# A change to a kernel

A Trainium2 kernel in Tile for eight cores. Each change is traced through the code before it is run; then its result is given, and at the end why.

## The inputs

From the reference program:

~~~python
D_MODEL = 2048
BATCH = 1
SEQ = 512
DEPTH = 1
CHUNK = 64
W_A = D_MODEL // 2
W_B = D_MODEL // 2
D_MIX = W_A + W_B
H_A = 8
D_K = W_A // H_A
D_V = W_A // H_A
CONV_WIDTH = 31
N_IN = 4 * W_A + 3 * W_B
EPS = 1e-6
LB_FLOOR = 1e-30
kernel_name = "hgrn2_conformer_hybrid_trunk"
_drawn_inputs = setup_float32
def setup_float32(seed: int = 0) -> dict:
    key = jax.random.key(0)
    ks = jax.random.split(key, 12)
    f32 = jnp.float32
    x = jax.random.normal(ks[0], (BATCH, SEQ, D_MODEL), f32)
    pre_norm_g = 1.0 + 0.05 * jax.random.normal(ks[1], (DEPTH, D_MODEL), f32)
    post_norm_g = 1.0 + 0.05 * jax.random.normal(ks[2], (DEPTH, D_MODEL), f32)
    w_in = jax.random.normal(ks[3], (DEPTH, D_MODEL, N_IN), f32) * D_MODEL ** -0.5
    lb_logits = 0.5 * jax.random.normal(ks[4], (DEPTH, W_A), f32)
    hg_norm_g = 1.0 + 0.05 * jax.random.normal(ks[5], (DEPTH, D_V), f32)
    dw_kernel = jax.random.normal(ks[6], (DEPTH, CONV_WIDTH, W_B), f32) * CONV_WIDTH ** -0.5
    dw_bias = 0.02 * jax.random.normal(ks[7], (DEPTH, W_B), f32)
    conv_ln_g = 1.0 + 0.05 * jax.random.normal(ks[8], (DEPTH, W_B), f32)
    conv_ln_b = 0.02 * jax.random.normal(ks[9], (DEPTH, W_B), f32)
    w_out = jax.random.normal(ks[10], (DEPTH, D_MIX, D_MODEL), f32) * D_MIX ** -0.5
    return {"x": x, "pre_norm_g": pre_norm_g, "post_norm_g": post_norm_g, "w_in": w_in,
            "lb_logits": lb_logits, "hg_norm_g": hg_norm_g, "dw_kernel": dw_kernel,
            "dw_bias": dw_bias, "conv_ln_g": conv_ln_g, "conv_ln_b": conv_ln_b, "w_out": w_out}
def setup_float32(seed=0):
    import zlib
    import numpy as np
    out = dict(_drawn_inputs(seed))
    spreads = {}
    factors = {'dw_bias': 3.836, 'conv_ln_g': 2.777, 'conv_ln_b': 7.651}
    for name, (base, spread) in spreads.items():
        noise = np.random.default_rng([zlib.crc32(name.encode()), seed]).standard_normal(out[name].shape)
        drawn = base * np.exp(spread * noise) if base else spread * noise
        out[name] = __import__('jax').numpy.asarray(drawn.astype(out[name].dtype))
    for name, factor in factors.items():
        out[name] = (out[name] * factor).astype(out[name].dtype)
    return out
def setup_inputs():
    return {k: jnp.asarray(v).astype(jnp.bfloat16) for k, v in setup_float32(0).items()}
~~~

## The kernel

This version passes the check below.

~~~python
import numpy as np
import ml_dtypes
import concourse.bass as bass
import concourse.tile as tile
from concourse import mybir
from concourse.libnrt import CoreAddress, get_dma_mask_from_physical
from concourse.replica_groups import logical_to_physical_core_id
F32 = mybir.dt.float32
BF = mybir.dt.bfloat16
U16 = mybir.dt.uint16
ALU = mybir.AluOpType
ACT = mybir.ActivationFunctionType
AX = mybir.AxisListType
P = 128
T = 512
D = 2048
KT = D // P
NTT = T // P
DS = D // 8
TAPS = 31
EPS = 1e-6
LB_FLOOR = 1e-30
LEVELS = [1, 2, 4, 8, 16, 32, 64]
GROUPS = [list(range(8))]
G_Q, G_F, G_V, G_GA, G_U, G_UG, G_GB = range(7)
R_LB, R_HG, R_DB, R_LG, R_LBI, R_DW, R_ALL = 0, 1, 2, 3, 4, 5, 36
NTB = 8
AW = T + 4 * (NTB - 1)
def input_shard_spec():
    ax = ("core_a", "core_b", "hbm")
    return {
        "lb_logits": (None, ax),
        "dw_kernel": (None, None, ax),
        "dw_bias": (None, ax),
        "conv_ln_g": (None, ax),
        "conv_ln_b": (None, ax),
        "post_norm_g": (None, ax),
        "w_out": (None, None, ax),
    }
C_MASK, C_ONE2, C_I4, C_ALL = 0, 448, 456, 488
def _const_tables():
    s = np.arange(P)[:, None]
    ident = np.eye(P, dtype=np.float32)
    masks = []
    for m in LEVELS:
        nb = P // (2 * m)
        t = np.concatenate([np.arange(j * 2 * m + m, j * 2 * m + 2 * m) for j in range(nb)])[None, :]
        masks.append(((s // (2 * m)) == (t // (2 * m))) & ((s % (2 * m)) < m))
    masks = np.concatenate(masks, axis=1).astype(np.float32)
    one2 = np.zeros((P, 8), np.float32)
    one2[:, 0] = 1.0
    one2[:, 3] = 1.0
    one2[:, 4] = 1.0 / P
    i4 = np.tile(np.eye(32, dtype=np.float32), (4, 1))
    cb = np.concatenate([masks, one2, i4], axis=1).astype(ml_dtypes.bfloat16)
    return ident.astype(ml_dtypes.bfloat16), cb
def kernel(tc: tile.TileContext, ins: dict, outs: list) -> None:
    nc = tc.nc
    out = outs[0]
    x = ins["x"][0]
    w_in = ins["w_in"][0]
    w_out = ins["w_out"][0]
    pid = nc.partition_id()
    id_np, cb_np = _const_tables()
    id_d = nc.inline_tensor(id_np, name="idtab")
    cb_d = nc.inline_tensor(cb_np, name="cbtab")
    ET = mybir.EngineType
    from contextlib import ExitStack
    with ExitStack() as es:
        const = es.enter_context(tc.sbuf_pool(name="const", bufs=1))
        big = es.enter_context(tc.sbuf_pool(name="big", bufs=1))
        wk = es.enter_context(tc.sbuf_pool(name="wk", bufs=2))
        pp = es.enter_context(tc.psum_pool(name="pp", bufs=1))
        pt = es.enter_context(tc.psum_pool(name="pt", bufs=3))
        py = es.enter_context(tc.psum_pool(name="py", bufs=4))
        es.enter_context(tc.manual_schedule(
            engines={ET.PE, ET.DVE, ET.Activation, ET.Pool, ET.SP}))
        V, A, G, PE = nc.vector, nc.scalar, nc.gpsimd, nc.tensor
        wg = {g: big.tile([P, KT, P], BF, name=f"w{g}") for g in range(7)}
        wo = big.tile([P, KT, DS], BF, name="wo")
        ident_t = const.tile([P, P], BF, name="ident")
        ident = ident_t[:]
        gvec = const.tile([KT, P], BF, name="gvec")
        vec = const.tile([R_ALL, P], BF, name="vec")
        cb = const.tile([P, C_ALL], BF, name="cb")
        gpost = const.tile([P, DS], BF, name="gpost")
        def load_w(g, k0_=0, k1_=KT):
            nc.sync.dma_start(
                out=wg[g][:, k0_:k1_, :],
                in_=w_in[k0_ * P:k1_ * P, bass.ds(pid * P + g * 1024, P)].rearrange("(k p) n -> p k n", p=P))
        xf = big.tile([P, NTT, D], BF, name="xf")
        def xs(i):
            return xf[:, i, bass.ds(pid * DS, DS)]
        for c in range(4):
            nc.sync.dma_start(out=xf[:, :, c * T:(c + 1) * T], in_=x[:, c * T:(c + 1) * T].rearrange("(i p) n -> p i n", p=P))
            load_w(G_F, 4 * c, 4 * c + 4)
        load_w(G_UG, 0, 4)
        load_w(G_UG, 4, 8)
        nc.sync.dma_start(out=cb[:], in_=cb_d[:, :])
        load_w(G_UG, 8, 12)
        load_w(G_UG, 12, 16)
        A.preload_act_table_set("sigmoid_and_others")
        A.dma_start(out=ident, in_=id_d[:, :])
        G.dma_start(out=gvec[:], in_=ins["pre_norm_g"].rearrange("a (k p) -> (a k) p", p=P))
        A.dma_start(out=vec[R_LB:R_LB + 1, :], in_=ins["lb_logits"][:, :])
        A.dma_start(out=vec[R_DW:R_DW + TAPS, :], in_=ins["dw_kernel"][0])
        A.dma_start(out=vec[R_HG:R_HG + 1, :], in_=ins["hg_norm_g"][:, :])
        A.dma_start(out=vec[R_LBI:R_LBI + 1, :], in_=ins["conv_ln_b"][:, :])
        G.dma_start(out=vec[R_DB:R_DB + 1, :], in_=ins["dw_bias"][:, :])
        G.dma_start(out=vec[R_LG:R_LG + 1, :], in_=ins["conv_ln_g"][:, :])
        def load_rest():
            for k in range(0, KT, 4):
                load_w(G_U, k, k + 4)
            for g in (G_Q, G_V, G_GA, G_GB):
                load_w(g)
            nc.sync.dma_start(out=wo[:], in_=w_out.rearrange("(k p) n -> p k n", p=P))
            nc.sync.dma_start(out=gpost[:], in_=ins["post_norm_g"][:, :].to_broadcast([P, DS]))
        ones = const.tile([P, P], BF, name="ones")
        V.memset(ones[:], 1.0)
        negh = const.tile([P, 4], F32, name="negh")
        G.memset(negh[:], -0.5)
        epst = const.tile([P, 1], F32, name="epst")
        G.memset(epst[:], EPS)
        euler = const.tile([P, 1], F32, name="euler")
        G.memset(euler[:], float(np.e))
        wps = pp.tile([P, T], F32, name="wps", tag="pp")
        for r in range(32):
            PE.matmul(wps[:, 0:P], lhsT=ones[:], rhs=ones[:], start=True, stop=True)
        hTk = [big.tile([P, T], BF, name=f"hT{k}") for k in range(KT)]
        ssall = big.tile([P, 8, NTT], F32, name="ssall")
        shall = big.tile([P, 8, 2 * NTT], F32, name="shall")
        mxa = [big.tile([P, 8, 256], BF, name=f"mxa{h}") for h in range(2)]
        mxb = [big.tile([P, 8, 256], BF, name=f"mxb{h}") for h in range(2)]
        ssq = [big.tile([P, 8], F32, name=f"ssq{i}") for i in range(NTT)]
        fin = [big.tile([P, 8, DS], BF, name=f"fin{i}") for i in range(NTT)]
        cc = es.enter_context(tc.collective(
            replica_groups=GROUPS, shared_outs=[t[:] for t in [ssall, shall] + mxa + mxb + ssq + fin], sems=16))
        sem_i = [0]
        def gather(dst, src, pattern):
            s_ = cc.sems[sem_i[0]]
            sem_i[0] += 1
            inc = cc.remote_dma_broadcast_einops(dst[:], src, remote_sem=s_, repeat=pattern)
            cc.wait_inc(s_, inc, acquire=[dst[:]])
        gt = const.tile([P, KT], F32, name="gt")
        vt = const.tile([P, R_ALL], F32, name="vt")
        vtb = const.tile([P, TAPS], BF, name="vtb")
        lbt = const.tile([P, 6], F32, name="lbt")
        lg = vt[:, R_LB:R_LB + 1]
        oml = lbt[:, 4:5]
        lbf = lbt[:, 5:6]
        kbs = [big.tile([P, T], BF, name=f"kb{li}") for li in range(7)]
        st = wk.tile([P, NTT], F32, name="st", bufs=1)
        rs = wk.tile([P, NTT], F32, name="rs", bufs=1)
        rv = wk.tile([P, NTT], F32, name="rv", bufs=1)
        def hT(k):
            return hTk[k][:]
        def clear_kb(lo, hi):
            for li in range(lo, hi):
                G.memset(kbs[li][:], 0.0)
        apad = big.tile([P, AW + 4], BF, name="apad")
        G.memset(apad[:, 0:TAPS - 1], 0.0)
        G.memset(apad[:, T + TAPS - 1:], 0.0)
        wsh = const.tile([P, 4, NTB], BF, name="wsh")
        G.memset(wsh[:], 0.0)
        clear_kb(0, 7)
        gps = pt.tile([P, KT], BF, name="gps", tag="pt")
        PE.transpose(gps[:], gvec[:], ident_t[0:KT, 0:KT])
        V.tensor_copy(gt[:], gps[:])
        fps = py.tile([P, T], F32, name="fps", tag="py")
        js = wk.tile([P, NTT, DS], BF, name="js", bufs=1)
        def pair_in(h):
            for k in (2 * h, 2 * h + 1):
                pool, tag = ((pt, "pt"), (pp, "pp"))[k % 4 == 3]
                ps = pool.tile([P, T], BF, name="tp", tag=tag)
                for i in range(NTT):
                    PE.transpose(ps[:, i * P:(i + 1) * P], xf[:, i, k * P:(k + 1) * P], ident)
                if k % 2 == 0:
                    V.tensor_scalar(hTk[k][:], ps[:], gt[:, k:k + 1], None, ALU.mult)
                else:
                    A.mul(hTk[k][:], ps[:], gt[:, k:k + 1])
        def pair_f(h):
            for k in (2 * h, 2 * h + 1):
                PE.matmul(fps[:], lhsT=wg[G_F][:, k, :], rhs=hT(k), start=(k == 0), stop=(k == KT - 1))
        def squares():
            for i in range(NTT):
                if i % 2 == 0:
                    A.activation(js[:, i, :], xs(i), ACT.Square, accum_out=st[:, i:i + 1])
                else:
                    V.scalar_tensor_tensor(js[:, i, :], xs(i), 1.0, xs(i), ALU.mult, ALU.mult,
                                           accum_out=st[:, i:i + 1])
            gather(ssall, st[:], "R p f -> S p R f")
            G.memset(wg[G_U][:, :, 0:1], 0.0)
            load_rest()
        erep = const.tile([P, 4, 4, 32], BF, name="erep")
        def constants1():
            vps = pt.tile([P, R_ALL], BF, name="vps", tag="pt")
            PE.transpose(vps[:], vec[:], ident_t[0:R_ALL, 0:R_ALL])
            V.tensor_copy(vt[:], vps[:])
            V.tensor_copy(vtb[:], vps[:, R_DW:R_ALL])
            V.tensor_tensor(out=lbt[:, 0:1], in0=lg, in1=lg, op=ALU.max)
            V.tensor_tensor(out=lbt[:, 0:1], in0=lg, in1=lbt[:, 0:1], op=ALU.subtract)
            G.tensor_tensor(out=lbt[:, 1:2], in0=euler[:], in1=lbt[:, 0:1], op=ALU.pow)
            V.tensor_copy(erep[:], ident.rearrange("p (g c) -> p g c", g=4).unsqueeze(2).to_broadcast([P, 4, 4, 32]))
        def constants2():
            tps = pt.tile([P, 4, TAPS], F32, name="tps", tag="pt")
            for g in range(4):
                PE.matmul(tps[:, g, :], lhsT=erep[:, g, :, :].rearrange("p j c -> p (j c)"),
                          rhs=vtb[:], start=True, stop=True)
            for j in range(4):
                nb = len(range(j, TAPS, 4))
                V.tensor_copy(wsh[32 * j:32 * j + 32, :, 0:nb], tps[32 * j:32 * j + 32, :, j::4])
            V.reciprocal(lbt[:, 2:3], lbt[:, 1:2])
            V.tensor_tensor(out=lbt[:, 1:2], in0=lbt[:, 1:2], in1=lbt[:, 2:3], op=ALU.mult)
            V.tensor_tensor(out=lbt[:, 3:4], in0=lbt[:, 1:2], in1=lbt[:, 1:2], op=ALU.subtract)
            V.tensor_scalar(oml, lbt[:, 3:4], -1.0, 1.0, ALU.mult, ALU.add)
            V.tensor_scalar(lbf, lbt[:, 3:4], LB_FLOOR, None, ALU.max)
        pair_in(0)
        pair_in(1)
        for h in range(6):
            pair_f(h)
            if h == 1:
                constants1()
            if h + 2 < 6:
                pair_in(h + 2)
        pair_in(6)
        pair_in(7)
        squares()
        maskx = big.tile([P, 7, NTT, 64], BF, name="maskx")
        A.copy(maskx[:], cb[:, C_MASK:C_MASK + 448].rearrange("p (l j) -> p l j", l=7)
                      .unsqueeze(2).to_broadcast([P, 7, NTT, 64]))
        pair_f(6)
        pair_f(7)
        def project(g, pool, tag):
            ps = pool.tile([P, T], F32, name="pj", tag=tag)
            for k in range(KT):
                PE.matmul(ps[:], lhsT=wg[g][:, k, :], rhs=hT(k), start=(k == 0), stop=(k == KT - 1))
            return ps
        V.tensor_reduce(rv[:], ssall[:].rearrange("p r f -> p f r"), axis=AX.X, op=ALU.add)
        V.tensor_scalar(rv[:], rv[:], 1.0 / D, EPS, ALU.mult, ALU.add)
        G.tensor_tensor(out=rs[:], in0=rv[:], in1=negh[:], op=ALU.pow)
        dgr = wk.tile([P, NTT, P], BF, name="dgr", bufs=1)
        for i in range(NTT):
            V.tensor_scalar(dgr[:, i, :], ident, rs[:, i:i + 1], None, ALU.mult)
        constants2()
        ugps = py.tile([P, T], F32, name="ugps", tag="py")
        for k in range(12):
            PE.matmul(ugps[:], lhsT=wg[G_UG][:, k, :], rhs=hT(k), start=(k == 0), stop=False)
        rps = pt.tile([P, T], F32, name="rps", tag="pt")
        for i in range(NTT):
            PE.matmul(rps[:, i * P:(i + 1) * P], lhsT=ones[:], rhs=dgr[:, i, :], start=True, stop=True)
        rsb = wk.tile([P, T], F32, name="rsb", bufs=1)
        V.tensor_copy(rsb[:], rps[:])
        zf = wk.tile([P, T], F32, name="zf", bufs=1)
        wd = big.tile([P, 4, NTB, 32], BF, name="wd")
        for g in range(4):
            G.tensor_tensor(
                out=wd[:, g, :, :], in0=cb[:, C_I4:C_I4 + 32].unsqueeze(1).to_broadcast([P, NTB, 32]),
                in1=wsh[:, g, :].unsqueeze(2).to_broadcast([P, NTB, 32]), op=ALU.mult)
        sf = wk.tile([P, T], F32, name="sf", bufs=1)
        snf = wk.tile([P, T], F32, name="snf", bufs=1)
        Km = wk.tile([P, T], F32, name="Km", bufs=1)
        f = wk.tile([P, T], F32, name="f", bufs=1)
        k0 = wk.tile([P, T], BF, name="k0", bufs=1)
        for k in range(12, KT):
            PE.matmul(ugps[:], lhsT=wg[G_UG][:, k, :], rhs=hT(k), start=False, stop=(k == KT - 1))
        sug = wk.tile([P, T], F32, name="sug", bufs=1)
        tots = [f]
        def key_level(li):
            m = LEVELS[li]
            nb = T // (2 * m)
            tv = tots[-1][:].rearrange("p (b two) -> p b two", two=2)
            kv = Km[:].rearrange("p (b two m) -> p b two m", two=2, m=m)
            kbv = kbs[li][:].rearrange("p (b two m) -> p b two m", two=2, m=m)
            G.tensor_copy(kbv[:, :, 0, :], kv[:, :, 0, :])
            ntot = wk.tile([P, nb], F32, name=f"tot{li}", bufs=1)
            V.tensor_tensor(out=ntot[:], in0=tv[:, :, 0], in1=tv[:, :, 1], op=ALU.mult)
            V.tensor_tensor(out=kv[:, :, 0, :], in0=kv[:, :, 0, :],
                            in1=tv[:, :, 1:2].to_broadcast([P, nb, m]), op=ALU.mult)
            tots.append(ntot)
        V.tensor_tensor(out=zf[:], in0=fps[:], in1=rsb[:], op=ALU.mult)
        A.activation(snf[:], zf[:], ACT.Sigmoid, scale=-1.0)
        A.activation(sf[:], zf[:], ACT.Sigmoid)
        V.tensor_tensor(out=sug[:], in0=ugps[:], in1=rsb[:], op=ALU.mult)
        A.activation(sug[:], sug[:], ACT.Sigmoid)
        V.tensor_scalar(Km[:], snf[:], oml, None, ALU.mult)
        V.tensor_scalar(f[:], sf[:], oml, lbf, ALU.mult, ALU.add)
        A.copy(k0[:], Km[:])
        key_level(0)
        V.tensor_tensor(out=sug[:], in0=sug[:], in1=rsb[:], op=ALU.mult)
        key_level(1)
        ps = project(G_U, pp, "pp")
        V.tensor_tensor(out=apad[:, TAPS - 1:T + TAPS - 1], in0=ps[:], in1=sug[:], op=ALU.mult)
        key_level(2)
        acv = big.tile([P, 4, AW], BF, name="acv")
        for j in range(4):
            for g in range(4):
                o_, i_ = acv[32 * j:32 * j + 32, g, :], apad[32 * g:32 * g + 32, j:j + AW]
                if g == 3:
                    A.copy(o_, i_)
                elif g == 2:
                    G.tensor_copy(o_, i_)
                else:
                    V.tensor_copy(o_, i_)
        key_level(3)
        qps = project(G_Q, py, "py")
        cps = py.tile([P, T], F32, name="cps", tag="py")
        for b in range(NTB):
            for g in range(4):
                PE.matmul(cps[32 * g:32 * g + 32, :], lhsT=wd[:, g, b, :], rhs=acv[:, g, 4 * b:4 * b + T],
                          start=(b == 0), stop=(b == NTB - 1))
        scale = float(P) ** -0.5
        q0 = wk.tile([P, T], BF, name="q0", bufs=1)
        Qm = wk.tile([P, T], F32, name="Qm", bufs=1)
        V.scalar_tensor_tensor(q0[:], qps[:], scale, rsb[:], ALU.mult, ALU.mult)
        V.tensor_tensor(out=Qm[:], in0=q0[:], in1=f[:], op=ALU.mult)
        key_level(4)
        yb = big.tile([P, T], BF, name="yb")
        ysq = wk.tile([P, T], BF, name="ysq", bufs=1)
        shl = big.tile([P, 2, NTT], F32, name="shl")
        S = big.tile([P, T], BF, name="S")
        vps4 = pp.tile([P, NTT, P], F32, name="vps4", tag="pp")
        def values(n0, n1):
            for n in range(n0, n1):
                i, k = divmod(n, KT)
                PE.matmul(vps4[:, i, :], lhsT=hT(k)[:, i * P:(i + 1) * P], rhs=wg[G_V][:, k, :],
                          start=(k == 0), stop=(k == KT - 1))
        def merge(li, lps):
            m = LEVELS[li]
            sv = S[:].rearrange("p (b two m) -> p b two m", two=2, m=m)
            mk = maskx[:, li, :, :].rearrange("p c j -> p (c j)").bitcast(U16).rearrange("p (b m) -> p b m", m=m)
            V.copy_predicated(sv[:, :, 1, :], mk,
                              lps[:].rearrange("p c j -> p (c j)").rearrange("p (b m) -> p b m", m=m))
        gbps = py.tile([P, T], F32, name="gbps", tag="py")
        def gate(ps, g, k0_, k1_):
            for k in range(k0_, k1_):
                PE.matmul(ps[:], lhsT=wg[g][:, k, :], rhs=hT(k), start=(k == 0), stop=(k == KT - 1))
        def fill(li):
            values(min(16 * li, 64), min(16 * li + 16, 64))
            gate(gbps, G_GB, *((0, 0), (0, 0), (0, 0), (0, 0), (0, 5), (5, 10), (10, 14))[li])
        kf = wk.tile([P, T], BF, name="kf", bufs=1)
        qf = wk.tile([P, T], BF, name="qf", bufs=1)
        vsb = big.tile([P, NTT, P], BF, name="vsb")
        kn = wk.tile([P, 3, P], BF, name="kn", bufs=1)
        ybt = wk.tile([P, NTT, P], BF, name="ybt", bufs=1)
        st1 = wk.tile([P, 3, P], F32, name="st1", bufs=1)
        stb = wk.tile([P, 3, P], BF, name="stb", bufs=1)
        lv = wk.tile([P, 6, NTT], F32, name="lv", bufs=1)
        ynt = wk.tile([P, NTT, P], BF, name="ynt", bufs=1)
        yn = wk.tile([P, T], BF, name="yn", bufs=1)
        sy = wk.tile([P, T], BF, name="sy", bufs=1)
        prev = None
        for li, m in enumerate(LEVELS):
            nb = T // (2 * m)
            qv = Qm[:].rearrange("p (b two m) -> p b two m", two=2, m=m)
            tv = tots[li][:].rearrange("p (b two) -> p b two", two=2)
            qb = wk.tile([P, T // 2], BF, name=f"qb{li}", bufs=1)
            A.copy(qb[:].rearrange("p (b m) -> p b m", m=m), qv[:, :, 1, :])
            if li == 0:
                A.activation(yb[:], cps[:], ACT.Identity, bias=vt[:, R_DB:R_DB + 1])
            if li == 1:
                A.activation(ysq[:], cps[:], ACT.Square, bias=vt[:, R_DB:R_DB + 1])
            V.tensor_tensor(out=qv[:, :, 1, :], in0=qv[:, :, 1, :],
                            in1=tv[:, :, 0:1].to_broadcast([P, nb, m]), op=ALU.mult)
            if li == 1:
                V.tensor_tensor(out=S[:].rearrange("p (c t) -> p c t", c=NTT), in0=dps[:],
                                in1=ident.unsqueeze(1).to_broadcast([P, NTT, P]), op=ALU.mult)
            if prev is not None:
                merge(li - 1, prev)
            if li < 2:
                key_level(5 + li)
            if li == 2:
                G.tensor_copy(kf[:], Km[:])
            fill(li)
            if li == 0:
                dps = pt.tile([P, NTT, P], F32, name="dps", tag="pt")
                for c in range(NTT):
                    PE.matmul(dps[:, c, :], lhsT=k0[:, c * P:(c + 1) * P], rhs=q0[:, c * P:(c + 1) * P],
                              start=True, stop=True)
            if li == 6:
                A.copy(stb[:], st1[:])
                ynp = pt.tile([P, NTT, P], BF, name="ynp", tag="pt")
                for i in range(NTT):
                    PE.transpose(ynp[:, i, :], ynt[:, i, :], ident)
                gate(gbps, G_GB, 14, 16)
            lps = pt.tile([P, NTT, 64], F32, name="lps", tag="pt")
            for c in range(NTT):
                PE.matmul(lps[:, c, :], lhsT=kbs[li][:, c * P:(c + 1) * P],
                          rhs=qb[:, c * 64:(c + 1) * 64], start=True, stop=True)
            prev = lps
            if li == 1:
                sps = pt.tile([P, 2, NTT], F32, name="sps", tag="pt")
                for u, src in enumerate((yb, ysq)):
                    for i in range(NTT):
                        PE.matmul(sps[:, u, i:i + 1], lhsT=src[:, i * P:(i + 1) * P], rhs=cb[:, C_ONE2:C_ONE2 + 1],
                                  start=True, stop=True)
                A.copy(shl[:], sps[:])
                gather(shall, shl[:].rearrange("p a b -> p (a b)"), "R p f -> S p R f")
            if li == 2:
                ytp = pt.tile([P, NTT, P], BF, name="ytp", tag="pt")
                for i in range(NTT):
                    PE.transpose(ytp[:, i, :], yb[:, i * P:(i + 1) * P], ident)
                A.copy(ybt[:], ytp[:])
            if li == 3:
                kn_ps = pt.tile([P, 3, P], BF, name="kn_ps", tag="pt")
                for c in range(3):
                    PE.transpose(kn_ps[:, c, :], kf[:, c * P:(c + 1) * P], ident)
                A.copy(kn[:], kn_ps[:])
            if li == 3:
                lvs = lv[:, 0:2, :].rearrange("p a b -> p (a b)")
                V.tensor_reduce(lvs, shall[:].rearrange("p r f -> p f r"), axis=AX.X, op=ALU.add)
                V.tensor_scalar(lv[:, 0, :], lv[:, 0, :], -1.0 / 1024, None, ALU.mult)
                V.tensor_scalar(lv[:, 1, :], lv[:, 1, :], 1.0 / 1024, None, ALU.mult)
                V.tensor_tensor(out=lv[:, 2, :], in0=lv[:, 0, :], in1=lv[:, 0, :], op=ALU.mult)
                V.tensor_tensor(out=lv[:, 2, :], in0=lv[:, 1, :], in1=lv[:, 2, :], op=ALU.subtract)
                V.tensor_scalar(lv[:, 2, :], lv[:, 2, :], 0.0, EPS, ALU.max, ALU.add)
                G.tensor_tensor(out=lv[:, 3, :], in0=lv[:, 2, :], in1=negh[:], op=ALU.pow)
                G.tensor_tensor(out=lv[:, 4, :], in0=lv[:, 0, :], in1=lv[:, 3, :], op=ALU.mult)
            if li == 4:
                V.tensor_tensor(out=vsb[:], in0=vps4[:], in1=rs[:].unsqueeze(2).to_broadcast([P, NTT, P]), op=ALU.mult)
            if li == 5:
                ups = pt.tile([P, 3, P], F32, name="ups", tag="pt")
                for c in range(3):
                    PE.matmul(ups[:, c, :], lhsT=kn[:, c, :], rhs=vsb[:, c, :], start=True, stop=True)
                V.tensor_copy(st1[:, 0, :], ups[:, 0, :])
                V.scalar_tensor_tensor(st1[:, 1, :], st1[:, 0, :], tots[-1][:, 1:2], ups[:, 1, :], ALU.mult, ALU.add)
                V.scalar_tensor_tensor(st1[:, 2, :], st1[:, 1, :], tots[-1][:, 2:3], ups[:, 2, :], ALU.mult, ALU.add)
                for i in range(NTT):
                    A.activation(ynt[:, i, :], ybt[:, i, :], ACT.Identity, scale=lv[:, 3, i:i + 1],
                                 bias=lv[:, 4, i:i + 1])
            if li == 6:
                G.tensor_copy(qf[:], Qm[:])
                ynf = ynp[:].rearrange("p c t -> p (c t)")
                A.activation(sy[:], ynf, ACT.Sigmoid, scale=vt[:, R_LG:R_LG + 1], bias=vt[:, R_LBI:R_LBI + 1])
        A.activation(yn[:], ynf, ACT.Identity, scale=vt[:, R_LG:R_LG + 1], bias=vt[:, R_LBI:R_LBI + 1])
        merge(6, prev)
        zgb = wk.tile([P, T], BF, name="zgb", bufs=1)
        sgb = wk.tile([P, T], BF, name="sgb", bufs=1)
        V.tensor_tensor(out=zgb[:], in0=gbps[:], in1=rsb[:], op=ALU.mult)
        gaps = [pp.tile([P, 256], F32, name="gaps0", tag="pp"), pt.tile([P, 256], F32, name="gaps1", tag="pt")]
        def gate_half(h, k0_, k1_):
            for k in range(k0_, k1_):
                PE.matmul(gaps[h][:], lhsT=wg[G_GA][:, k, :], rhs=hT(k)[:, h * 256:(h + 1) * 256],
                          start=(k == 0), stop=(k == KT - 1))
        gate_half(0, 0, 5)
        ops = py.tile([P, T], F32, name="ops", tag="py")
        for c in range(NTT):
            sl = slice(c * P, (c + 1) * P)
            PE.matmul(ops[:, sl], lhsT=vsb[:, c, :], rhs=S[:, sl], start=True, stop=(c == 0))
            if c:
                PE.matmul(ops[:, sl], lhsT=stb[:, c - 1, :], rhs=qf[:, sl], start=False, stop=True)
        osq = wk.tile([P, T], BF, name="osq", bufs=1)
        A.activation(osq[:], ops[:], ACT.Square)
        A.activation(sgb[:], zgb[:], ACT.Sigmoid)
        osb = wk.tile([P, T], BF, name="osb", bufs=1)
        A.mul(osb[:], ops[:], vt[:, R_HG:R_HG + 1])
        V.tensor_tensor(out=yn[:], in0=yn[:], in1=sy[:], op=ALU.mult)
        V.tensor_tensor(out=yn[:], in0=zgb[:], in1=yn[:], op=ALU.mult)
        mixb = [big.tile([P, 256], BF, name=f"mixb{h}") for h in range(2)]
        mixa = [big.tile([P, 256], BF, name=f"mixa{h}") for h in range(2)]
        half = [slice(0, 256), slice(256, 512)]
        gate_half(0, 5, 12)
        oms = pt.tile([P, NTT], F32, name="oms", tag="pt")
        for i in range(NTT):
            PE.matmul(oms[:, i:i + 1], lhsT=osq[:, i * P:(i + 1) * P], rhs=cb[:, C_ONE2 + 4:C_ONE2 + 5],
                      start=True, stop=True)
        orr = wk.tile([P, 2 * NTT], F32, name="orr", bufs=1)
        V.tensor_scalar(orr[:, 0:4], oms[:], EPS, None, ALU.add)
        G.tensor_tensor(out=orr[:, 4:6], in0=orr[:, 0:2], in1=negh[:, 0:2], op=ALU.pow)
        for h in range(2):
            V.tensor_tensor(out=mixb[h][:], in0=yn[:, half[h]], in1=sgb[:, half[h]], op=ALU.mult)
        for h in range(2):
            gather(mxb[h], mixb[h][:], "R p f -> S p R f")
        G.tensor_tensor(out=orr[:, 6:8], in0=orr[:, 2:4], in1=negh[:, 2:4], op=ALU.pow)
        gate_half(0, 12, 16)
        zga = wk.tile([P, T], BF, name="zga", bufs=1)
        sga = wk.tile([P, T], BF, name="sga", bufs=1)
        odg = wk.tile([P, NTT, P], BF, name="odg", bufs=1)
        rbc = []
        def onorm_rows(h):
            pool, tag = ((pt, "pt"), (pp, "pp"))[h]
            rb = pool.tile([P, 256], F32, name="rbc", tag=tag)
            for u in range(2):
                PE.matmul(rb[:, u * P:(u + 1) * P], lhsT=ones[:], rhs=odg[:, 2 * h + u, :], start=True, stop=True)
            rbc.append(rb)
        def gate_out(h):
            V.tensor_tensor(out=zga[:, half[h]], in0=gaps[h][:], in1=rsb[:, half[h]], op=ALU.mult)
            A.activation(sga[:, half[h]], zga[:, half[h]], ACT.Sigmoid)
        def mix_out(h):
            V.tensor_tensor(out=mixa[h][:], in0=zga[:, half[h]], in1=rbc[h][:], op=ALU.mult)
            gather(mxa[h], mixa[h][:], "R p f -> S p R f")
        def gated(h):
            V.tensor_tensor(out=zga[:, half[h]], in0=zga[:, half[h]], in1=osb[:, half[h]], op=ALU.mult)
            V.tensor_tensor(out=zga[:, half[h]], in0=zga[:, half[h]], in1=sga[:, half[h]], op=ALU.mult)
        gate_out(0)
        for i in (0, 1):
            V.tensor_scalar(odg[:, i, :], ident, orr[:, 4 + i:5 + i], None, ALU.mult)
        for i in (2, 3):
            A.mul(odg[:, i, :], ident, orr[:, 4 + i:5 + i])
        gate_half(1, 0, 6)
        onorm_rows(0)
        gated(0)
        mix_out(0)
        gate_half(1, 6, 16)
        onorm_rows(1)
        gate_out(1)
        gated(1)
        mix_out(1)
        A.preload_act_table_set("sqrt_and_others")
        yps = [py.tile([P, DS], F32, name=f"yps{i}", tag="py") for i in range(NTT)]
        def y_half(i, src, o, first):
            for k in range(8):
                PE.matmul(yps[i][:], lhsT=src[i // 2][:, k, (i % 2) * P:(i % 2 + 1) * P],
                          rhs=wo[:, o + k, :], start=(first and k == 0), stop=(not first and k == 7))
        sq = [wk.tile([P, 1], F32, name=f"sq{i}", bufs=1) for i in range(NTT)]
        jq = wk.tile([P, DS], BF, name="jq")
        rr = wk.tile([P, 4, 3], F32, name="rr", bufs=1)
        dgy = wk.tile([P, NTT, P], BF, name="dgy", bufs=1)
        HD = D // 2
        ysc = [wk.tile([P, HD], BF, name=f"ysc{u}", bufs=1) for u in range(2)]
        ot = [[big.tile([P, HD], BF, name=f"ot{i}_{u}") for u in range(2)] for i in range(NTT)]
        fsem = cc.sems[10:14]
        def scaled(i):
            V.tensor_tensor(out=fin[i][:, 0, :], in0=yps[i][:], in1=gpost[:], op=ALU.mult)
            A.activation(jq[:], yps[i][:], ACT.Square, accum_out=sq[i][:])
        def send(i, last=False):
            for arm in tc.SwitchCoreId([ET.Pool]):
                rank = arm.logical % 8
                if not rank:
                    continue
                dst = logical_to_physical_core_id(arm.logical - rank, arm.node_id_4)
                to = CoreAddress.from_physical(dst)
                mask = get_dma_mask_from_physical(int(arm) % P, dst)
                cc.remote_dma(fin[i][:, rank, :], fin[i][:, 0, :], remote_sem=fsem[i], pid=to.pnc,
                              routing_id=to.rid, dma_engine_mask=mask, local_sem=cc.sems[15])
                if last:
                    cc.wait_inc(cc.sems[15], NTT * mask.bit_count(),
                                acquire_for_writing=[t[:, 0, :] for t in fin], block_collective=True)
        def sums(i):
            s_ = cc.sems[sem_i[0]]
            sem_i[0] += 1
            inc = cc.remote_dma_broadcast_einops(ssq[i][:], sq[i][:], remote_sem=s_, repeat="R p f -> S p (R f)",
                                                 local_sem=cc.sems[14])
            cc.wait_inc(s_, inc, acquire=[ssq[i][:]])
        def root(i):
            V.tensor_reduce(rr[:, i, 0:1], ssq[i][:], axis=AX.X, op=ALU.add)
            A.activation(rr[:, i, 1:2], rr[:, i, 0:1], ACT.Sqrt, scale=1.0 / D, bias=epst[:])
            V.reciprocal(rr[:, i, 2:3], rr[:, i, 1:2])
            if i:
                V.tensor_scalar(dgy[:, i, :], ident, rr[:, i, 2:3], None, ALU.mult)
        def apply(i):
            if i:
                xps = [pool.tile([P, T], F32, name="xps", tag=tag)
                       for pool, tag in (((pt, "pt"), (pt, "pt")), ((pt, "pt"), (pp, "pp")))[i % 2]]
            for arm in tc.SwitchCoreId([ET.DVE, ET.Activation, ET.SP, ET.Pool] + ([ET.PE] if i else [])):
                rank = arm.logical % 8
                if rank:
                    continue
                base = arm.logical
                me = logical_to_physical_core_id(base, arm.node_id_4)
                inc = sum(get_dma_mask_from_physical(logical_to_physical_core_id(base + r, arm.node_id_4),
                                                     me).bit_count() for r in range(1, 8))
                cc.wait_inc(fsem[i], inc, acquire=[fin[i][:, 1:8, :]])
                lo = fin[i][:, 0:4, :].rearrange("p r n -> p (r n)")
                hi = fin[i][:, 4:8, :].rearrange("p r n -> p (r n)")
                rows = slice(i * P, (i + 1) * P)
                r_ = rr[:, i, 2:3]
                V.tensor_scalar(ysc[0][:], lo, r_, None, ALU.mult)
                if i:
                    for u in range(2):
                        PE.matmul(xps[u][:], lhsT=ident, rhs=xf[:, i, HD + u * T:HD + (u + 1) * T], start=True, stop=False)
                    for u in range(2):
                        PE.matmul(xps[u][:], lhsT=dgy[:, i, :], rhs=hi[:, u * T:(u + 1) * T], start=False, stop=True)
                        A.copy(ot[i][1][:, u * T:(u + 1) * T], xps[u][:])
                else:
                    A.mul(ysc[1][:], hi, r_)
                V.tensor_tensor(out=ot[i][0][:], in0=ysc[0][:], in1=xf[:, i, 0:HD], op=ALU.add)
                nc.sync.dma_start(out=out[0, rows, 0:HD], in_=ot[i][0][:])
                if not i:
                    V.tensor_tensor(out=ot[i][1][:], in0=ysc[1][:], in1=xf[:, i, HD:D], op=ALU.add)
                nc.sync.dma_start(out=out[0, rows, HD:D], in_=ot[i][1][:])
        for i in range(3):
            y_half(i, mxb, 8, True)
        for i in range(2):
            y_half(i, mxa, 0, False)
            scaled(i)
            send(i)
            sums(i)
        y_half(3, mxb, 8, True)
        y_half(2, mxa, 0, False)
        y_half(3, mxa, 0, False)
        root(0)
        root(1)
        apply(0)
        scaled(2)
        send(2)
        sums(2)
        apply(1)
        scaled(3)
        send(3, last=True)
        sums(3)
        root(2)
        apply(2)
        root(3)
        apply(3)
        cc.wait_inc(cc.sems[14], 4 * nc.gpsimd.remote_dma_broadcast_local_sem_inc,
                    acquire_for_writing=[t[:] for t in sq], block_collective=True)
~~~

## The check

Each version is built for the chip and then run in the instruction-level simulator with its race detector on. The run must end, and the outputs must be finite and agree with the reference within bounds. A version can fail by a data race, a semaphore race, a deadlock, NaN or inf, wrong values, a read of memory that it has not written, or a refusal by the build. The simulator fills memory that was never written with NaN and refuses most reads of bytes that still belong to an earlier tile. Tile gives a tile its slot at its first write; tiles of one tag take their slots in the order in which the code first writes them, while other ready work may be reordered; a deadlock over slots is found when the kernel is built.

## Change 1, to the kernel above

~~~diff
--- before.py
+++ after.py
@@ -515,12 +515,12 @@
         jq = wk.tile([P, DS], BF, name="jq")
         rr = wk.tile([P, 4, 3], F32, name="rr", bufs=1)
         dgy = wk.tile([P, NTT, P], BF, name="dgy", bufs=1)
-        HD = D // 2
-        ysc = [wk.tile([P, HD], BF, name=f"ysc{u}", bufs=1) for u in range(2)]
-        ot = [[big.tile([P, HD], BF, name=f"ot{i}_{u}") for u in range(2)] for i in range(NTT)]
+        ysc = [wk.tile([P, T], BF, name=f"ysc{u}", bufs=1) for u in range(4)]
+        ot = [[big.tile([P, T * (1 + u // 2)], BF, name=f"ot{i}_{u}") for u in range(3)] for i in range(NTT)]
         fsem = cc.sems[10:14]
         def scaled(i):
             V.tensor_tensor(out=fin[i][:, 0, :], in0=yps[i][:], in1=gpost[:], op=ALU.mult)
+        def squares(i):
             A.activation(jq[:], yps[i][:], ACT.Square, accum_out=sq[i][:])
         def send(i, last=False):
             for arm in tc.SwitchCoreId([ET.Pool]):
@@ -541,66 +541,110 @@
             inc = cc.remote_dma_broadcast_einops(ssq[i][:], sq[i][:], remote_sem=s_, repeat="R p f -> S p (R f)",
                                                  local_sem=cc.sems[14])
             cc.wait_inc(s_, inc, acquire=[ssq[i][:]])
+        def total(i):
+            V.tensor_reduce(rr[:, i, 0:1], ssq[i][:], axis=AX.X, op=ALU.add)
         def root(i):
-            V.tensor_reduce(rr[:, i, 0:1], ssq[i][:], axis=AX.X, op=ALU.add)
             A.activation(rr[:, i, 1:2], rr[:, i, 0:1], ACT.Sqrt, scale=1.0 / D, bias=epst[:])
+        def recip(i):
             V.reciprocal(rr[:, i, 2:3], rr[:, i, 1:2])
             if i:
                 V.tensor_scalar(dgy[:, i, :], ident, rr[:, i, 2:3], None, ALU.mult)
-        def apply(i):
-            if i:
-                xps = [pool.tile([P, T], F32, name="xps", tag=tag)
-                       for pool, tag in (((pt, "pt"), (pt, "pt")), ((pt, "pt"), (pp, "pp")))[i % 2]]
-            for arm in tc.SwitchCoreId([ET.DVE, ET.Activation, ET.SP, ET.Pool] + ([ET.PE] if i else [])):
-                rank = arm.logical % 8
-                if rank:
+        def arrive(i, arm):
+            me = logical_to_physical_core_id(arm.logical, arm.node_id_4)
+            inc = sum(get_dma_mask_from_physical(logical_to_physical_core_id(arm.logical + r, arm.node_id_4),
+                                                 me).bit_count() for r in range(1, 8))
+            cc.wait_inc(fsem[i], inc, acquire=[fin[i][:, 1:8, :]])
+        def cols(i, u):
+            return fin[i][:, 2 * u:2 * u + 2, :].rearrange("p r n -> p (r n)")
+        def xcols(i, u):
+            return xf[:, i, u * T:(u + 1) * T]
+        def put(i, u0, u1):
+            nc.sync.dma_start(out=out[0, i * P:(i + 1) * P, u0 * T:u1 * T], in_=oq(i, u0, u1))
+        def oq(i, u0, u1):
+            return (ot[i][u0] if u0 < 2 else ot[i][2])[:, 0:(u1 - u0) * T]
+        def res(i, u):
+            return ot[i][u][:] if u < 2 else ot[i][2][:, (u - 2) * T:(u - 1) * T]
+        def scale(i, u):
+            V.tensor_scalar(ysc[u][:], cols(i, u), rr[:, i, 2:3], None, ALU.mult)
+        def add(eng, i, u):
+            eng.tensor_tensor(out=res(i, u), in0=ysc[u][:], in1=xcols(i, u), op=ALU.add)
+        def mix(i, u, ps):
+            PE.matmul(ps[:], lhsT=dgy[:, i, :], rhs=cols(i, u), start=False, stop=True)
+            A.copy(res(i, u), ps[:])
+        def head():
+            for arm in tc.SwitchCoreId([ET.DVE, ET.Activation, ET.SP, ET.Pool]):
+                if arm.logical % 8:
                     continue
-                base = arm.logical
-                me = logical_to_physical_core_id(base, arm.node_id_4)
-                inc = sum(get_dma_mask_from_physical(logical_to_physical_core_id(base + r, arm.node_id_4),
-                                                     me).bit_count() for r in range(1, 8))
-                cc.wait_inc(fsem[i], inc, acquire=[fin[i][:, 1:8, :]])
-                lo = fin[i][:, 0:4, :].rearrange("p r n -> p (r n)")
-                hi = fin[i][:, 4:8, :].rearrange("p r n -> p (r n)")
-                rows = slice(i * P, (i + 1) * P)
-                r_ = rr[:, i, 2:3]
-                V.tensor_scalar(ysc[0][:], lo, r_, None, ALU.mult)
-                if i:
-                    for u in range(2):
-                        PE.matmul(xps[u][:], lhsT=ident, rhs=xf[:, i, HD + u * T:HD + (u + 1) * T], start=True, stop=False)
-                    for u in range(2):
-                        PE.matmul(xps[u][:], lhsT=dgy[:, i, :], rhs=hi[:, u * T:(u + 1) * T], start=False, stop=True)
-                        A.copy(ot[i][1][:, u * T:(u + 1) * T], xps[u][:])
-                else:
-                    A.mul(ysc[1][:], hi, r_)
-                V.tensor_tensor(out=ot[i][0][:], in0=ysc[0][:], in1=xf[:, i, 0:HD], op=ALU.add)
-                nc.sync.dma_start(out=out[0, rows, 0:HD], in_=ot[i][0][:])
-                if not i:
-                    V.tensor_tensor(out=ot[i][1][:], in0=ysc[1][:], in1=xf[:, i, HD:D], op=ALU.add)
-                nc.sync.dma_start(out=out[0, rows, HD:D], in_=ot[i][1][:])
+                total(0)
+                root(0)
+                recip(0)
+                total(1)
+                root(1)
+                arrive(0, arm)
+                for u in (2, 3):
+                    A.mul(ysc[u][:], cols(0, u), rr[:, 0, 2:3])
+                scale(0, 0)
+                recip(1)
+                add(V, 0, 0)
+                put(0, 0, 1)
+                scale(0, 1)
+                add(V, 0, 1)
+                put(0, 1, 2)
+                add(G, 0, 2)
+                add(V, 0, 3)
+                put(0, 2, 4)
+                arrive(1, arm)
+                for u in (0, 2):
+                    scale(1, u)
+                    add(V, 1, u)
+        def rest(xps):
+            for arm in tc.SwitchCoreId([ET.DVE, ET.Activation, ET.SP, ET.Pool, ET.PE]):
+                if arm.logical % 8:
+                    continue
+                for i in (1, 2, 3):
+                    for u in (1, 3):
+                        PE.matmul(xps[i][u // 2][:], lhsT=ident, rhs=xcols(i, u), start=True, stop=False)
+                    if i > 1:
+                        total(i)
+                        root(i)
+                        recip(i)
+                        arrive(i, arm)
+                    for u in (0, 1, 2, 3):
+                        if u % 2:
+                            mix(i, u, xps[i][u // 2])
+                        elif i > 1:
+                            scale(i, u)
+                            add(V, i, u)
+                        if u != 2:
+                            put(i, u - u // 3, u + 1)
         for i in range(3):
             y_half(i, mxb, 8, True)
-        for i in range(2):
-            y_half(i, mxa, 0, False)
-            scaled(i)
-            send(i)
-            sums(i)
+        y_half(0, mxa, 0, False)
+        scaled(0)
+        squares(0)
+        send(0)
+        sums(0)
+        y_half(1, mxa, 0, False)
+        squares(1)
+        scaled(1)
+        send(1)
+        sums(1)
         y_half(3, mxb, 8, True)
         y_half(2, mxa, 0, False)
         y_half(3, mxa, 0, False)
-        root(0)
-        root(1)
-        apply(0)
+        head()
+        squares(2)
         scaled(2)
         send(2)
         sums(2)
-        apply(1)
+        squares(3)
         scaled(3)
         send(3, last=True)
         sums(3)
-        root(2)
-        apply(2)
-        root(3)
-        apply(3)
+        xt = ((pt, "pt"), (pt, "pt")), ((pt, "pt"), (pp, "pp"))
+        xps = {i: [pool.tile([P, T], F32, name=f"xps{i}_{j}", tag=tag) for j, (pool, tag) in enumerate(xt[1 - i % 2])]
+               for i in (1, 2)}
+        xps[3] = xps[1]
+        rest(xps)
         cc.wait_inc(cc.sems[14], 4 * nc.gpsimd.remote_dma_broadcast_local_sem_inc,
                     acquire_for_writing=[t[:] for t in sq], block_collective=True)
~~~

### Trace

1. Hunks in order.
 - Storage: `ysc` goes from two [P,1024] tiles to four [P,512]. `ot[i]` goes from two [P,1024] to widths 512, 512, 1024. `HD` goes.
 - `scaled` splits into `scaled` (DVE, `fin[i][:,0,:]`) and `squares(i)` (ACT, `sq[i]`). `root` splits into `total`, `root`, `recip`.
 - `apply` is replaced by `arrive`, `cols`, `xcols`, `put`, `oq`, `res`, `scale`, `add`, `mix`, `head`, `rest`. These touch `fin`, `xf`, `rr`, `dgy`, `out` and `fsem`.
 - The calling order changes: tile rows 0 and part of 1 go in `head`, the remainder in `rest` after both remaining sends. The `xps` tiles become four (three `pt`, one `pp`), and row 3 reuses row 1's pair.

2. Space. Old `ysc`: 2*1024*2 = 4096 bytes; new: 4*512*2 = 4096. Old `ot`: 4*2*2048 = 16384 bytes; new: 4*(1024+1024+2048) = 16384. No growth.

3. Do the reused names break earlier uses? `scale` was a float read in `V.scalar_tensor_tensor(q0[:], qps[:], scale, ...)`, and that call runs before `def scale(i, u)` rebinds it. `squares()` without arguments is called before `def squares(i)`. No earlier nested function reads either name later. Keyword uses such as `scale=1.0 / D` are unaffected. `HD` and `apply` have no remaining reader.

4. Index arithmetic. `cols(i,u)` is `fin[i][:, 2u:2u+2, :]`, 2*256 = 512 columns, matching `xcols` at u*512. u=3 takes ranks 6 and 7, and columns 1536 to 2047. `res(i,2)` is `ot[i][2][:,0:512]`; `res(i,3)` is `[:,512:1024]`. In `rest`, `put(i, u - u // 3, u + 1)` gives (0,1), (1,2), skips u=2, then (2,4). `oq(i,2,4)` is `ot[i][2][:,0:1024]`, written to output columns 1024 to 2047. All four quarters are covered for rows 1 to 3, and row 0 has (0,1), (1,2), (2,4).

5. Is every output quarter written before its `put`? Row 0: quarters 0 and 1 by `add(V,...)`, quarter 2 by `add(G,0,2)`, quarter 3 by `add(V,0,3)`, all before `put(0,2,4)`. Row 1: `head` writes u=0 and u=2 through `scale` and `add`; `rest` writes u=1 and u=3 through `mix`, then puts. Rows 2 and 3: u=0 and 2 under `elif i > 1`, u=1 and 3 by `mix`. Nothing is missing, and each tile is tracked, so the DMA waits on its writers whichever engine they ran on.

6. `ysc` reuse. `ysc[2]` is written by `A.mul`, read by GpSimd, then overwritten by DVE's `scale(1,2)`. That write-after-read crosses engines, but it is on a Tile tile, so a semaphore is generated. GpSimd and DVE write disjoint halves of `ot[0][2]`. GpSimd's operands `ysc`, `xf` and `ot` are all SBUF; the Trainium skill's PSUM page bars GpSimd from PSUM only, so this operand set is legal.

7. `rr` and `dgy`. In `head`: `total(0)`, `root(0)`, `recip(0)`, `total(1)`, `root(1)`, with `recip(1)` after `scale(0,0)`. `scale(0,0)` reads `rr[:,0,2:3]`, written by `recip(0)`. `scale(1,0)` reads `rr[:,1,2:3]`, after `recip(1)`. `dgy[:,1,:]` comes from `recip(1)` with i=1, and `mix(1,...)` reads it in `rest`. For i=2 and 3, `recip(i)` precedes `mix` in the same trip. Row 0 never uses `dgy`. These now run only on the rank-0 arm, and every reader is on that arm.

8. Does PE in `rest` read `fin[1]` without a wait? `arrive(1, arm)` is in `head`, whose engine list lacks PE. Its `acquire=[fin[i][:, 1:8, :]]` declares the received bytes on a tracked tile, and `dgy[:,1,:]` is likewise written in `head`. The PE reads in `rest` therefore depend on both, across two blocks guarded by the same `arm.logical % 8` test. DVE also reads `fin[1]` after the acquire in `head`. How the builder lowers the cross-block edge is not printed; the declared dependency covers the access.

9. Slots for `xps`. `pt` has three buffers. i=1 picks `xt[0]`, two `pt`; i=2 picks `xt[1]`, one `pt` and one `pp`; i=3 aliases i=1. First writes come in the order xps1_0, xps1_1, xps2_0, filling exactly three. Earlier `pt` tiles (`gaps1`, `oms`, the first `rbc`) have their last reads in `gate_out(1)`, the `orr` add and `mix_out(0)`. The `pp` tile before is the second `rbc`, read in `mix_out(1)`. All precede `head`, so no slot waits on something inside `rest`.

10. PSUM accumulation. Each tile is 512 fp32, one bank. `start=True, stop=False` with `ident` opens one group per bank, and `mix` closes it with `start=False, stop=True`. The skill's rule that a second `first_mm` clears another open group applies only within one bank and quadrant; here each bank has one open group. Row 3's opening matmul overwrites row 1's banks, but the ACT copy of row 1 reads the same tile first, so Tile orders it. PE in trip 3 waits only on ACT copies of trip 1, whose inputs PE has already issued.

11. `yps[i]` is read by ACT and DVE, now in swapped order for rows 1, 2 and 3. Both read one bank, which the skill says collides even read against read. Tile serialises two engines on the same bank of a tensor, so either order is safe.

12. Cross-core waits. Core 0's `head` waits on `fsem[0]`, `fsem[1]` and `ssq[0]`, `ssq[1]`. The other cores issue `send(0)`, `sums(0)`, `send(1)`, `sums(1)` before skipping `head`, and none needs core 0's `head` for those. Others may wait in `sums(2)` for core 0's contribution, which follows `head`; `head` needs nothing from their `sums(2)`. In `rest`, `arrive(2)` and `arrive(3)` need sends 2 and 3, issued unconditionally by others beforehand. No cycle.

13. Semaphore counts. Gathers use indices 0 to 5 (two statistics, two `mxb`, two `mxa`), the sums 6 to 9. `fsem` is 10 to 13, each with one `arrive` and an unchanged sum over ranks 1 to 7. Index 15 still counts four sends, and 14 counts four broadcasts. The `apply` waits removed are `arrive(0..3)`, all present in the new code.

14. Weighing: no fault is established. The riskiest new access is PE reading `fin[1]` and `dgy[:,1,:]` in `rest` after they were acquired and written in `head`, which has no PE. The line `cc.wait_inc(fsem[i], inc, acquire=[fin[i][:, 1:8, :]])`, with tracking of the `dgy` tile, closes it. The next risk is full use of the three `pt` slots, closed by `xps[3] = xps[1]`. The forecast is that the version should pass.

Verdict before the run: it passes the check (chance of passing: 84 in 100).

### Result

The version passed the check.

## Why change 1 passed

A near version deadlocked:

~~~text
concourse.bass_interp.DeadlockException: Deadlock detected!
Tile xps3_0_4798 (needed by I-4828, InstMatmult from kernel.py::606) is waiting for a slot of tag 'pt' of pool 'pt' (bufs=3); all of that tag's slots are held by xps1_0_4794, xps1_1_4795, xps2_0_4796.
If the tiles on a line above must be live at the same time, raise bufs= for their tag or give some of them another tag.
Core 0, ins I-4829, InstMatmult from kernel.py::606 deadlocked waiting for instruction I-4828, InstMatmult from kernel.py::606 to start in instruction I-4829
Core 0, ins I-4838, InstMatmult from kernel.py::572 deadlocked waiting for instruction I-4829, InstMatmult from kernel.py::606 to start in instruction I-4838
[cut]
~~~

From that version to this one:

~~~diff
--- before.py
+++ after.py
@@ -644,5 +644,6 @@
         xt = ((pt, "pt"), (pt, "pt")), ((pt, "pt"), (pp, "pp"))
         xps = {i: [pool.tile([P, T], F32, name=f"xps{i}_{j}", tag=tag) for j, (pool, tag) in enumerate(xt[1 - i % 2])]
-               for i in (1, 2, 3)}
+               for i in (1, 2)}
+        xps[3] = xps[1]
         rest(xps)
         cc.wait_inc(cc.sems[14], 4 * nc.gpsimd.remote_dma_broadcast_local_sem_inc,
~~~

The tightest place is tag `pt` in `rest`. `xps[1]` needs two `pt` slots and `xps[2]` one `pt` and one `pp`. The `pt` pool has `bufs=3`, so the three are full by trip 2. Row 3 needs two more banks. The line `xps[3] = xps[1]` gives it row 1's tiles: no fourth slot is asked for, and row 3's opening matmul is ordered on the same tile after row 1's `A.copy(res(i, u), ps[:])`.

The near version ran its comprehension over `(1, 2, 3)`, making five `pt` tiles. Its message says `xps3_0_4798`, first written by I-4828, waits while all three slots are held by `xps1_0_4794`, `xps1_1_4795` and `xps2_0_4796`. I-4829 waits for I-4828, and I-4838 for I-4829.

Row 1's copies precede that write in the code, yet the slots had not come back. The likely reason is that all trips sit in one `tc.SwitchCoreId` block, and the `xps` tiles used there are released only after it; the message does not name the release. In the kernel before the change each `apply(i)` opened its own block, so at most two `pt` tiles of this kind were used per block.

The deciding rule comes from the message: a tile's first write must find a free slot of its tag.

On a chip. No chip run of this version is shown, and a pass in the simulator leaves that open.

The trace in hindsight. The forecast was right. Step 9, which counted three `pt` slots and noted that row 3 aliases row 1, decided it, with step 10 ordering the overwrite. Neither asked whether row 1's slots could return inside the block.

Step 10 is false in "PE in trip 3 waits only on ACT copies of trip 1": that holds for the opening matmuls; `mix(3, ...)` also needs `dgy` from `recip(3)` and the bytes announced by `arrive(3, arm)`.

Step 12 is false in "Others may wait in `sums(2)` for core 0's contribution": that `cc.wait_inc` only declares a count, and the only reader of `ssq[2]` is `total(2)` on core 0.

The pass settles, for the simulator, the cross-block PE reads left open in step 8.

To carry over. When several control blocks are merged into one and, as here, its arms use the same tiles, count every such tile of a tag first written inside the merged block against `bufs`, without assuming that a tile whose last read is done gives its slot back before the block ends.
